# A change to a kernel

A Trainium2 kernel in Tile for eight cores. Each change is traced through the code before it is run; then its result is given, and at the end why.

## The inputs

From the reference program:

~~~python
D_MODEL = 1024
BATCH = 1
SEQ = 1024
DEPTH = 1
D_HEAD = 64
A_WIDTH = D_MODEL // 4
B_HEADS = (D_MODEL // 2) // D_HEAD
B_WIDTH = B_HEADS * D_HEAD
C_WIDTH = D_MODEL // 4
D_MIX = A_WIDTH + B_WIDTH + C_WIDTH
SPLIT_SIZES = (A_WIDTH, A_WIDTH, A_WIDTH,
               B_WIDTH, B_WIDTH, B_WIDTH,
               C_WIDTH, C_WIDTH)
IN_COLS = sum(SPLIT_SIZES)
DILATED_BRANCHES = ((128, 1), (512, 4), (2048, 16))
BLK = 128
NUM_BUCKETS = 32
MAX_DISTANCE = 2048
SHORT_CONV = 3
CONFORMER_CONV = 31
FFN_CONV = 3
D_FF = ((8 * D_MODEL // 3 + 127) // 128) * 128
EPS = 1e-6
NEG = -1e30
kernel_name = 'hybrid_shortconv_dilatedattn_conformer_trunk'
_drawn_inputs = setup_float32
def setup_float32(seed: int = 0) -> dict:
    key = jax.random.key(0)
    ks = jax.random.split(key, 20)
    f32 = jnp.float32
    def nrm(k, shape, scale):
        return jax.random.normal(k, shape, f32) * scale
    return {
        'x': nrm(ks[0], (BATCH, SEQ, D_MODEL), 1.0),
        'norm_mix_g': 1.0 + nrm(ks[1], (DEPTH, D_MODEL), 0.02),
        'w_in': nrm(ks[2], (DEPTH, D_MODEL, IN_COLS), D_MODEL ** -0.5),
        'conv_a_w': nrm(ks[3], (DEPTH, SHORT_CONV, A_WIDTH), SHORT_CONV ** -0.5),
        'conv_c_w': nrm(ks[4], (DEPTH, CONFORMER_CONV, C_WIDTH), CONFORMER_CONV ** -0.5),
        'conv_c_b': nrm(ks[5], (DEPTH, C_WIDTH), 0.02),
        'ln_c_g': 1.0 + nrm(ks[6], (DEPTH, C_WIDTH), 0.02),
        'ln_c_b': nrm(ks[7], (DEPTH, C_WIDTH), 0.02),
        'out_norm_g': 1.0 + nrm(ks[8], (DEPTH, D_MIX), 0.02),
        'w_out': nrm(ks[9], (DEPTH, D_MIX, D_MODEL), D_MIX ** -0.5),
        'norm_ffn_g': 1.0 + nrm(ks[10], (DEPTH, D_MODEL), 0.02),
        'w_up': nrm(ks[11], (DEPTH, D_MODEL, 2 * D_FF), D_MODEL ** -0.5),
        'conv_f_w': nrm(ks[12], (DEPTH, FFN_CONV, 2 * D_FF), FFN_CONV ** -0.5),
        'w_down': nrm(ks[13], (DEPTH, D_FF, D_MODEL), D_FF ** -0.5),
        'rel_bias': nrm(ks[14], (NUM_BUCKETS, B_HEADS), 0.5),
        'final_g': 1.0 + nrm(ks[15], (D_MODEL,), 0.02),
    }
def setup_float32(seed=0):
    import zlib
    import numpy as np
    out = dict(_drawn_inputs(seed))
    spreads = {}
    factors = {'conv_c_b': 3.675,
     'ln_c_g': 5.919,
     'ln_c_b': 7.292,
     'out_norm_g': 3.947,
     'norm_ffn_g': 5.157,
     'final_g': 2.867}
    for name, (base, spread) in spreads.items():
        noise = np.random.default_rng([zlib.crc32(name.encode()), seed]).standard_normal(out[name].shape)
        drawn = base * np.exp(spread * noise) if base else spread * noise
        out[name] = __import__('jax').numpy.asarray(drawn.astype(out[name].dtype))
    for name, factor in factors.items():
        out[name] = (out[name] * factor).astype(out[name].dtype)
    return out
def setup_inputs():
    return {k: jnp.asarray(v).astype(jnp.bfloat16) for k, v in setup_float32(0).items()}
~~~

## The kernel

This version passes the check below. Parts that the changes do not touch are left out, as marked.

~~~python
import math
import ml_dtypes
import numpy as np
import concourse.bass as bass
import concourse.tile as tile
from concourse import mybir
from concourse.libnrt import PhysicalAddress, get_dma_mask_from_physical, logical_to_physical_core_id
BF = mybir.dt.bfloat16
F32 = mybir.dt.float32
AF = mybir.ActivationFunctionType
ALU = mybir.AluOpType
AX = mybir.AxisListType
NEG = -1e30
EPS = 1e-6
S = 1024
D = 1024
DFF = 2816
L1, L3 = 383, 255
def input_shard_spec():
    return {}
def _bucket(dist):
    d = np.maximum(dist, 1).astype(np.float32)
    large = 16 + (np.log(d / np.float32(16)) / np.float32(math.log(128.0)) * np.float32(16)).astype(np.int32)
    large = np.minimum(large, 31)
    return np.where(dist < 16, dist, large)
# ... lines 26 to 46 left out
def _consts():
    ident = np.eye(128, dtype=np.float32)
    p = np.arange(128)
    i32 = (p[:, None] % 32 == np.arange(32)[None]).astype(np.float32)
    i16 = (p[:, None] % 16 == np.arange(16)[None]).astype(np.float32)
    m2 = (p[:, None] // 32 == np.arange(4)[None]).astype(np.float32)
    m3 = (p[:, None] // 16 == np.arange(8)[None]).astype(np.float32)
    return np.concatenate(
        [ident, -ident[::-1], i32, i16, m2, m3], axis=1
    ).astype(ml_dtypes.bfloat16)
def kernel(tc, ins, outs):
# ... lines 58 to 72 left out
    scr = nc.dram_tensor("c_scr", [1, ohw], BF)
    I32 = mybir.dt.int32
    scv = nc.dram_tensor("c_scv", [S, 64], BF)
    pid = nc.sync.partition_id()
    from contextlib import ExitStack
    with ExitStack() as st:
# ... lines 79 to 82 left out
        early = early_cm.enter_context(tc.sbuf_pool(name="early", bufs=1))
        def PS(shape, dt=F32, name="ps"):
            return psum.tile(shape, dt, name=name, tag="ps")
        MS = mybir.EngineType
        ms1 = ExitStack()
        ms1.enter_context(tc.manual_schedule(engines={MS.PE, MS.Activation, MS.DVE, MS.Pool, MS.SP}))
        rb = pool.tile([33, 1], BF, name="rb")
        nc.vector.memset(rb[32:33, :], 1.0)
        xts = []
        xT = early.tile([128, 8, 32 + S], BF, name="xT")
        vec = early.tile([70, 128], BF, name="vec")
        vecb = early.tile([28, 128], BF, name="vecb")
        cfl = pool.tile([44, 3, 128], BF, name="cf")
        VO = {}
        rows = [0, 0]
        def vrow(eng, which, nm, src, n):
            t = (vec, vecb)[which]
            r = rows[which]
            eng.dma_start(out=t[r : r + n, :], in_=src)
            VO[nm] = (which, r)
            rows[which] += n
        wqkv = early.tile([128, 8, 192], BF, name="wqkv")
        oht = early.tile([33, ohw], BF, name="oht")
        idn = pool.tile([128, 316], BF, name="idn")
        A23 = early.tile([128, 1552], BF, name="A23")
        ident = idn[:, 0:128]
        nflip = idn[:, 128:256]
        i32, i16, mk2, mk3 = idn[:, 256:288], idn[:, 288:304], idn[:, 304:308], idn[:, 308:316]
        A2 = A23[:, 0:512].rearrange("p (r q) -> p r q", r=4)
        A3 = A23[:, 512:1536].rearrange("p (r q) -> p r q", r=8)
        def load_x(i):
            xt = early.tile([128, D], BF, name="xt", tag="xt", bufs=8)
            nc.sync.dma_start(out=xt[:], in_=x[128 * i : 128 * i + 128, :])
            xts.append(xt)
# ... lines 117 to 126 left out
        def load_wqkv(j):
            nc.sync.dma_start(
                out=wqkv[:, :, 64 * j : 64 * j + 64],
                in_=w_in[:, :, bass.ds(pid * 64 + 768 + 512 * j, 64)],
            )
# ... lines 132 to 136 left out
        hmask = pool.tile([128, 1], F32, name="hmask")
        nc.sync.dma_start(out=hmask[:], in_=hm_t[bass.ds(pid, 1), :].rearrange("a p -> p a"))
        Rr = early.tile([128, 32 + S], F32, name="Rr")
        ones = pool.tile([128, 4, 128], BF, name="ones")
# ... lines 141 to 144 left out
        one1 = pool.tile([128, 1], F32, name="one1")
# ... lines 146 to 149 left out
        oT = [psacc.tile([128, 512], F32, name=f"oT{i}") for i in range(2)]
        def warm(n):
            wt = PS([128, 512], name="warm")
            for _ in range(n):
                nc.tensor.matmul(wt[:], lhsT=ones[:, 3, :], rhs=ones[:].rearrange("p a b -> p (a b)"), start=True, stop=True, skip_group_check=True)
        w_c = early.tile([128, 8, 512], BF, name="w_c")
        w_a = early.tile([128, 8, 768], BF, name="w_a")
        dg = early.tile([128, 62, 128], BF, name="dg")
        P1 = early.tile([128, 8, 256], BF, name="P1")
        P2a = early.tile([128, 4, 256], BF, name="P2a")
        P2b = early.tile([128, 4, 128], BF, name="P2b")
        P3 = early.tile([128, 8, 128], BF, name="P3")
        PT = [early.tile([128, 8, 128], BF, name=f"PT{i}") for i in range(5)]
        qa = early.tile([65, S], BF, name="qa")
        ka = early.tile([65, S], BF, name="ka")
        dr = early.tile([65, 1024], BF, name="dr")
        num = early.tile([64, 1024], BF, name="num")
        Vb = []
        for b in range(3):
            vb = early.tile([128, 8, 128], BF, name=f"V{b}")
# ... lines 170 to 173 left out
        onec = pool.tile([128, 3], BF, name="onec")
# ... lines 175 to 177 left out
        gate = pool.tile([64, 2], BF, name="gate")
        ysend = pool.tile([64, 8, 130], BF, name="ysend")
        yrecv = pool.tile([128, 8, 130], BF, name="yrecv")
        nc.vector.memset(ysend[:, 0, 0:2], 0.0)
        mhalf = pool.tile([128, 4], F32, name="mhalf")
        nc.gpsimd.memset(mhalf[:], -0.5)
        cmat = pool.tile([128, 2, 128], BF, name="cmat")
        nc.gpsimd.memset(cmat[:, 1, :], -1.0 / 256)
        warm(4)
        gfin = pool.tile([128, D], BF, name="gfin")
        gfr = early.tile([1, D], BF, name="gfr")
        wup01 = pool.tile([128, 2, 8, 2, 256], BF, name="wup01", tag="gather")
        wup = []
        def load_wup(t, c):
            for hf in range(2):
                o = hf * DFF + 256 * c
                nc.sync.dma_start(out=t[:, :, hf, :], in_=w_up[:, :, o : o + 256])
            wup.append(t)
        vecT = [pool.tile([128, 70], F32, name="vecT"), pool.tile([128, 28], F32, name="vecTb")]
        def vtrans(which):
            n = rows[which]
            vps = PS([128, n], BF, name="vps")
            nc.tensor.transpose(vps[:], (vec, vecb)[which][0:n, :], ident[0:n, 0:n])
            nc.vector.tensor_copy(vecT[which][:, 0:n], vps[:])
        def V(nm, i=0):
            w, r = VO[nm]
            return vecT[w][:, r + i : r + i + 1]
        ss = pool.tile([128, 8], F32, name="ss")
        rs = pool.tile([128, 8], F32, name="rs")
        rsb = pool.tile([128, 2, 8], BF, name="rsb")
        junk = early.tile([128, D], BF, name="junk")
        junkv = early.tile([128, D], BF, name="junkv")
        id32 = early.tile([128, 128], BF, name="id32")
        def xtile(i):
            tp = PS([128, 8, 128], BF, name="tp")
            for k in range(8):
                nc.tensor.transpose(tp[:, k, :], xts[i][:, 128 * k : 128 * k + 128], ident)
            if i == 1:
                nc.vector.scalar_tensor_tensor(
                    junkv[:], xts[i][:], 1.0, xts[i][:], op0=ALU.mult, op1=ALU.mult, accum_out=ss[:, i : i + 1]
                )
            else:
                nc.scalar.activation(junk[:], xts[i][:], AF.Square, accum_out=ss[:, i : i + 1])
            nc.vector.tensor_copy(xT[:, :, 32 + 128 * i : 160 + 128 * i], tp[:])
        def rstd(n):
            g = slice(4 * n, 4 * n + 4)
            nc.gpsimd.tensor_scalar(rs[:, g], ss[:, g], D * EPS, None, op0=ALU.add)
            nc.gpsimd.tensor_tensor(rs[:, g], rs[:, g], mhalf[:], op=ALU.pow)
            nc.gpsimd.tensor_copy(rsb[:, 0, g], rs[:, g])
            nc.gpsimd.tensor_tensor(rsb[:, 1, g], rs[:, g], rsb[:, 0, g], op=ALU.subtract)
        def rows_of_rstd(n):
            rp = PS([128, 4, 128], name="rrp")
            for j in range(4):
                for w in range(2):
                    nc.tensor.matmul(
                        rp[:, j, :],
                        lhsT=rsb[:, w, 4 * n + j : 4 * n + j + 1].to_broadcast([128, 128]),
                        rhs=id32[:],
                        start=(w == 0),
                        stop=(w == 1),
                    )
            return Rr[:, 32 + 512 * n : 544 + 512 * n], rp[:].rearrange("p j q -> p (j q)")
        zps = {}
        def zqk(n, lo=0, hi=8):
            xs = slice(32 + 512 * n, 544 + 512 * n)
            if lo == 0:
                zps[n] = PS([128, 512], name="zqk")
            for k in range(lo, hi):
                nc.tensor.matmul(zps[n][:], lhsT=wqkv[:, k, 0:128], rhs=xT[:, k, xs], start=(k == 0), stop=(k == 7))
        def zv(i):
            for k in range(8):
                nc.tensor.matmul(
                    zvp[i // 4][:, i % 4, :], lhsT=xT[:, k, 32 + 128 * i : 160 + 128 * i], rhs=wqkv[:, k, 128:192], start=(k == 0), stop=(k == 7)
                )
        def evac(n):
            sl = slice(512 * n, 512 * n + 512)
            xs = slice(32 + 512 * n, 544 + 512 * n)
            nc.vector.scalar_tensor_tensor(qa[0:64, sl], zps[n][0:64, :], -0.125, Rr[0:64, xs], op0=ALU.mult, op1=ALU.mult)
            nc.vector.tensor_tensor(ka[0:64, sl], zps[n][64:128, :], Rr[64:128, xs], op=ALU.mult)
# ... lines 257 to 267 left out
        bvt = early.tile([128, nb], BF, name="bvt")
        nc.vector.tensor_copy(bvt[:], bp[:])
        xtile(3)
        dga = 0
        def dgs(n, eng=nc.gpsimd):
            nonlocal dga
            for i in range(dga, dga + n):
                h, j = i // 31, i % 31
                eng.tensor_scalar(dg[:, 2 * j + h, :], ident, V("cc", 2 * j + h), 0.5, op0=ALU.mult, op1=ALU.mult)
            dga += n
        dgs(6)
        rstd(0)
        dgs(6)
        bq = PS([nb, 128], BF, name="bq")
        nc.tensor.transpose(bq[:], bvt[:], ident)
        bvec = early.tile([nb, 128], BF, name="bvec")
        nc.vector.tensor_copy(bvec[:], bq[:])
        nc.scalar.dma_start(out=scr[:, :].rearrange("o (b p) -> (o b) p", p=128), in_=bvec[:])
        T12 = early.tile([128, 2, 256], BF, name="T12")
        T3 = early.tile([128, 128], BF, name="T3")
# ... lines 288 to 296 left out
        woa = early.tile([128, 2, D], BF, name="woa")
        wob = early.tile([128, 4, D], BF, name="wob")
        woc = early.tile([128, 2, D], BF, name="woc")
# ... lines 300 to 306 left out
        for k in range(8):
            w = wqkv[:, k, 0:128]
            nc.vector.tensor_scalar(w, w, V("g_mix", k), None, op0=ALU.mult)
        xtile(6)
        xtile(7)
        nc.scalar.copy(*rr0)
        for lo, n, w, src in ((0, 4, 4, i32), (512, 8, 8, i16)):
            nc.vector.tensor_copy(
                A23[:, lo : lo + 129 * n].rearrange("p (r c) -> p r c", c=129)[:, :, 0:128:w],
                src.unsqueeze(1).to_broadcast([128, n, 128 // w]),
            )
        dgs(5, nc.vector)
        rstd(1)
        rs32 = pool.tile([128, 8], F32, name="rs32")
# ... lines 321 to 332 left out
        zvp = [PS([128, 4, 64], name="zv") for _ in range(2)]
        def vevac(lo, hi):
            nc.vector.tensor_tensor(
                Vb[0][:, lo:hi, 0:64], zvp[lo // 4][:], rs32[:, lo:hi].unsqueeze(2).to_broadcast([128, hi - lo, 64]), op=ALU.mult
            )
# ... lines 338 to 340 left out
        pact = nc.scalar.partition_id() * 128
        pdve = nc.vector.partition_id() * 128
        ppool = nc.gpsimd.partition_id() * 128
        hTo = early.tile([128, 8, 160], BF, name="hTo")
        xTo = pool.tile([128, 8, 130], BF, name="xTo")
        for k in range(8):
            nc.scalar.activation(hTo[:, k, :], xT[:, k, bass.ds(pact, 160)], AF.Copy, scale=V("g_mix", k))
        A2T = early.tile([128, 4, 128], BF, name="A2T")
        A3T = early.tile([128, 8, 128], BF, name="A3T")
# ... lines 350 to 354 left out
        ro = pool.tile([128, 160], BF, name="ro")
        nc.gpsimd.tensor_copy(ro[:], Rr[:, bass.ds(ppool, 160)])
        nc.gpsimd.tensor_tensor(hTo[:], hTo[:], ro[:].unsqueeze(1).to_broadcast([128, 8, 160]), op=ALU.mult)
        dgs(62 - dga)
        u = pool.tile([128, 2, 160], BF, name="u")
        late_sig = []
        def cproj(h):
            cp = oT[h][:, 0:320].rearrange("p (j t) -> p j t", j=2)
            for j in (1, 0):
                for k in range(8):
                    c = 256 * j + 128 * h
                    nc.tensor.matmul(cp[:, j, :], lhsT=w_c[:, k, c : c + 128], rhs=hTo[:, k, :], start=(k == 0), stop=(k == 7))
            th = pool.tile([128, 160], F32, name=f"sig{h}")
            def act():
                nc.scalar.activation(th[:], cp[:, 1, :], AF.Tanh, scale=0.5)
            if h == 0:
                act()
            else:
                late_sig.append(act)
            return lambda: nc.vector.scalar_tensor_tensor(u[:, h, :], th[:], 1.0, cp[:, 0, :], op0=ALU.add, op1=ALU.mult)
        asb = pool.tile([128, 2, 3, 132], BF, name="asb")
        aps = {}
        def aproj(h, js):
            if js[0] == 0:
                aps[h] = PS([128, 3, 132], name="ap")
            ap = aps[h]
            for j in js:
                c = 256 * j + 128 * h
                for k in range(8):
                    nc.tensor.matmul(ap[:, j, :], lhsT=w_a[:, k, c : c + 128], rhs=hTo[:, k, 28:160], start=(k == 0), stop=(k == 7))
            if js[-1] == 2:
                nc.scalar.copy(asb[:, h, :, :], ap[:])
# ... lines 387 to 391 left out
        nm = pool.tile([128, 24], F32, name="nm")
        m2 = nm[:, 8:16].rearrange("p (n r) -> p n r", n=2)
        def score(dst, q, k, bias):
            nc.tensor.matmul(dst, lhsT=q, rhs=k, start=True, stop=False)
            nc.tensor.matmul(dst, lhsT=nflip, rhs=bias, start=False, stop=True)
        def rmin(dst, src):
            nc.vector.tensor_reduce(dst, src, axis=AX.X, op=ALU.min)
        def ex(dst, src, c):
            nc.scalar.activation(dst, src, AF.Exp, bias=nm[:, c : c + 1], scale=-1.0)
        def qb(n):
            return q64[:, 128 * n : 128 * n + 128]
        def g1(n):
            sp = PS([128, 2, 256], name="sp")
            for j in range(2):
                score(sp[:, j, :], qb(n + j), k64[:, 128 * (n + j - 1) : 128 * (n + j + 1)], T1)
            rmin(nm[:, n : n + 2], sp[:])
            return sp
        def g1e():
            sp = PS([128, 512], name="sp")
            score(sp[:, 0:256], qb(7), k64[:, 768:1024], T1)
            score(sp[:, 256:384], qb(0), k64[:, 0:128], T1[:, 128:256])
            rmin(nm[:, 7:8], sp[:, 0:256])
            rmin(nm[:, 0:1], sp[:, 256:384])
            return sp
        def g2(rr):
            sp = PS([128, 2, 256], name="sp")
            for j in range(2):
                r = 2 * rr + j
                score(sp[:, j, :], q4[:, r, 128:256], k4[:, r, :], T2)
            rmin(m2[:, 1, 2 * rr : 2 * rr + 2], sp[:])
            for j in range(2):
                r = 2 * rr + j
                ex(P2a[:, r, :], sp[:, j, :], 12 + r)
        def g2e():
            sp = PS([128, 4, 128], name="sp")
            for r in range(4):
                score(sp[:, r, :], q4[:, r, 0:128], k4[:, r, 0:128], T2[:, 128:256])
            rmin(m2[:, 0, :], sp[:])
            for r in range(4):
                ex(P2b[:, r, :], sp[:, r, :], 8 + r)
        def g3(h):
            sp = PS([128, 4, 128], name="sp")
            for j in range(4):
                i = 4 * h + j
                score(sp[:, j, :], q8[:, i, :], k8[:, i, :], T3)
            rmin(nm[:, 16 + 4 * h : 20 + 4 * h], sp[:])
            for j in range(4):
                i = 4 * h + j
                ex(P3[:, i, :], sp[:, j, :], 16 + i)
        uc = pool.tile([128, 2, 130], BF, name="uc")
        cps = []
        def conv(h, lo, hi):
            if lo == 0:
                cps.append(PS([128, 130], name="cvp"))
            for j in range(lo, hi):
                nc.tensor.matmul(cps[h][:], lhsT=dg[:, 2 * j + h, :], rhs=u[:, h, j : j + 130], start=(j == 0), stop=(j == 30))
            if hi == 31:
                nc.scalar.activation(uc[:, h, :], cps[h][:], AF.Identity, bias=V("cb", h))
# ... lines 450 to 468 left out
        mpb = PS([128, 112], name="mp")
        mp, bs = mpb[:, 0:16], mpb[:, 16:112]
        X2 = pool.tile([128, 4, 2, 4], BF, name="X2")
        nc.vector.tensor_tensor(
# ... lines 473 to 479 left out
        X3 = pool.tile([128, 8, 8], BF, name="X3")
# ... lines 481 to 485 left out
        )
        def wobg(eng, h):
            if eng is nc.scalar:
                eng.mul(wob[:, h, :], wob[:, h, :], V("go", 2 + h))
            else:
                eng.tensor_scalar(wob[:, h, :], wob[:, h, :], V("go", 2 + h), None, op0=ALU.mult)
        s1s = [g1(1), g1(3)]
        s1s.append(g1(5))
        s1s.append(g1e())
        for r in range(4):
            nc.tensor.matmul(mp[:, 0:8], lhsT=A2[:, r, :], rhs=X2[:, r, :, :], start=(r == 0), stop=(r == 3))
        for i in range(8):
            nc.tensor.matmul(mp[:, 8:16], lhsT=A3[:, i, :], rhs=X3[:, i, :], start=(i == 0), stop=(i == 7))
        u0 = cproj(0)
        vtrans(1)
        mj = pool.tile([128, 8], BF, name="mj")
        nc.vector.tensor_copy(mj[:], mp[:, 0:8])
        nc.vector.tensor_tensor(mj[:], mp[:, 8:16], mj[:], op=ALU.min)
        nc.vector.tensor_tensor(mj[:], mj[:], nm[:, 0:8], op=ALU.min)
        nc.vector.tensor_copy(nm[:, 0:8], mj[:])
        u0()
        def ex1(lo, hi):
            for n in range(lo, hi):
                ex(P1[:, n, :], s1s[(n - 1) // 2][:, (n - 1) % 2, :], n)
# ... lines 510 to 513 left out
        for i in range(8):
            nc.tensor.matmul(bs[:, 32 + 8 * i : 40 + 8 * i], lhsT=A3T[:, i, :], rhs=mj[:], start=True, stop=True)
        u1 = cproj(1)
        wt = pool.tile([128, 24], F32, name="wt")
        bx = pool.tile([128, 96], F32, name="bx")
# ... lines 519 to 534 left out
        nc.vector.tensor_tensor(wt[:, 8:24], wt[:, 8:24], nm[:, 8:24], op=ALU.subtract)
        nc.scalar.activation(wt[:, 8:24], wt[:, 8:24], AF.Exp)
        late_sig[0]()
        ex1(4, 7)
        ex(P1[:, 7, :], s1s[3][:, 0:256], 7)
        first = [True, True]
        def pv(bank, dst, v, p, last=False):
            nc.tensor.matmul(dst, lhsT=v, rhs=p, start=first[bank], stop=last, skip_group_check=True)
            first[bank] = False
        o4 = [t[:].rearrange("p (s r) -> p r s", r=4) for t in oT]
        o8 = [t[:].rearrange("p (s r) -> p r s", r=8) for t in oT]
        def wscale(t, c):
            nc.vector.tensor_scalar(t, t, wt[:, c : c + 1], None, op0=ALU.mult)
        def tr(g, blocks, eng):
            tp = PS([128, 8, 128], BF, name="ptp")
            for i, b in enumerate(blocks):
                nc.tensor.transpose(tp[:, i, :], b, ident)
            n = len(blocks)
            (nc.vector.tensor_copy if eng else nc.scalar.copy)(PT[g][:, 0:n, :], tp[:, 0:n, :])
        b1 = [(n, j) for n in range(8) for j in range(2) if n + j]
        def pv1(g, bl):
            for i, (n, j) in enumerate(bl):
                pv(n // 4, oT[n // 4][:, 128 * (n % 4) : 128 * (n % 4) + 128], Vb[0][:, n - 1 + j, :], PT[g][:, i, :])
        conv(0, 0, 8)
        for r in range(4):
            wscale(P2a[:, r, :], 12 + r)
        for r in range(4):
            wscale(P2b[:, r, :], 8 + r)
        u1()
        tr(0, [P1[:, n, 128 * j : 128 * j + 128] for n, j in b1[:7]], 0)
        conv(0, 8, 14)
        tr(2, [P2a[:, r, 128 * j : 128 * j + 128] for r in range(4) for j in range(2)], 0)
        for i in range(8):
            wscale(P3[:, i, :], 16 + i)
        tr(3, [P2b[:, r, :] for r in range(4)], 0)
        pv1(0, b1[:7])
        tr(4, [P3[:, i, :] for i in range(8)], 1)
        tr(1, [P1[:, n, 128 * j : 128 * j + 128] for n, j in b1[7:]], 1)
        conv(0, 14, 18)
        for r in range(4):
            for j in range(2):
                pv(1, o4[1][:, r, :], Vb[1][:, 2 * r + j, :], PT[2][:, 2 * r + j, :])
        for r in range(4):
            pv(0, o4[0][:, r, :], Vb[1][:, 2 * r, :], PT[3][:, r, :])
        conv(0, 18, 24)
        pv1(1, b1[7:])
        for bk in range(2):
            for i in range(8):
                pv(bk, o8[bk][:, i, :], Vb[2][:, i, :], PT[4][:, i, 64 * bk : 64 * bk + 64], last=(i == 7))
        for h in range(4):
            wobg(nc.vector, h)
        goch = pool.tile([128, 2], F32, name="goch")
        lbh = pool.tile([128, 2], F32, name="lbh")
# ... lines 588 to 591 left out
        ya = pool.tile([128, 2, 130], BF, name="ya")
        yaf = pool.tile([128, 2, 130], F32, name="yaf")
        ah = pool.tile([128, 2, 132], F32, name="ah")
        ta = [pool.tile([128, 130], F32, name=f"ta{h}") for h in range(2)]
        def apath(h):
            nc.gpsimd.tensor_tensor(ah[:, h, :], asb[:, h, 2, :], asb[:, h, 0, :], op=ALU.mult)
            nc.vector.tensor_scalar(ta[h][:], ah[:, h, 0:130], V("ca", h), None, op0=ALU.mult)
            for j in (1, 2):
                nc.vector.scalar_tensor_tensor(ta[h][:], ah[:, h, j : j + 130], V("ca", 2 * j + h), ta[h][:], op0=ALU.mult, op1=ALU.add)
            nc.vector.tensor_tensor(yaf[:, h, :], asb[:, h, 1, 2:132], ta[h][:], op=ALU.mult)
        mid = pool.tile([2, 2], BF, name="mid")
        nc.vector.tensor_scalar(mid[:], ident[0:2, 0:2], hmask[0:2, :], None, op0=ALU.mult)
        def row_rstd(nm, sq, n, col, po, halo=None):
            st_ = po[:, 140:142]
            for c, t in ((0, 2), (1, 0)):
                for h in range(n):
                    nc.tensor.matmul(st_[:, c : c + 1], lhsT=sq[:, h, t : t + 128], rhs=onec[:, col : col + 1], start=(h == 0), stop=(h == n - 1))
            yield
            r_ = pool.tile([128, 2], BF, name=nm + "r")
            sb_ = pool.tile([128, 2], F32, name=nm + "b")
            nc.scalar.activation(sb_[:], st_, AF.Copy, bias=EPS)
            nc.gpsimd.tensor_tensor(r_[:], sb_[:], mhalf[:, 0:2], op=ALU.pow)
            yield
            nc.tensor.matmul(po[:, 2:130], lhsT=r_[:, 0:1].to_broadcast([128, 128]), rhs=ident, start=True, stop=True)
            nc.tensor.matmul(po[:, 0:2], lhsT=r_[0:2, 1:2].to_broadcast([2, 128]), rhs=halo if halo is not None else ident[0:2, 0:2], start=True, stop=True)
            yield po[:, 0:130]
        def cpath():
            cen = PS([128, 2, 130], name="cen")
            for h in range(2):
                for g in range(2):
                    nc.tensor.matmul(cen[:, h, :], lhsT=cmat[:, 0, :] if g == h else cmat[:, 1, :], rhs=uc[:, g, :], start=(g == 0), stop=(g == 1))
            sq2 = pool.tile([128, 2, 130], BF, name="sq2")
            nc.scalar.activation(sq2[:], cen[:], AF.Square)
            dc = pool.tile([128, 2, 130], F32, name="dc")
            for h in range(2):
                nc.vector.tensor_scalar(dc[:, h, :], cen[:, h, :], V("lg", h), None, op0=ALU.mult)
            nc.vector.tensor_copy(yrecv[64:128, 0:8:2, :], yrecv[0:64, 1:8:2, :])
            yield
            r = row_rstd("rc", sq2, 2, 0, misc[0][:, 0:256])
            next(r)
            next(r)
            yield
            rc = next(r)
            du = pool.tile([128, 2, 130], F32, name="du")
            nc.vector.tensor_tensor(du[:], dc[:], rc.unsqueeze(1).to_broadcast([128, 2, 130]), op=ALU.mult)
            ec = pool.tile([128, 2, 130], F32, name="ec")
            for h in range(2):
                nc.scalar.activation(ec[:, h, :], du[:, h, :], AF.Tanh, scale=0.5, bias=lbh[:, h : h + 1])
                nc.vector.tensor_scalar(du[:, h, :], du[:, h, :], V("lb", h), None, op0=ALU.add)
            yield
            nc.vector.scalar_tensor_tensor(du[:], ec[:], 1.0, du[:], op0=ALU.add, op1=ALU.mult)
            sqc = pool.tile([128, 2, 130], BF, name="sqc")
            nc.scalar.activation(sqc[:], du[:], AF.Square)
            yield
            r = row_rstd("rd", sqc, 2, 2, misc[1][:, 0:256])
            next(r)
            next(r)
            yield
            rd = next(r)
            for h in range(2):
                nc.vector.scalar_tensor_tensor(yc[:, h, :], du[:, h, :], goch[:, h : h + 1], rd, op0=ALU.mult, op1=ALU.mult)
            yield
        yc = pool.tile([128, 2, 130], BF, name="yc")
        cgen = cpath()
        rdb = pool.tile([128, 8], BF, name="rden")
        dps = PS([128, 8], name="dps")
        nc.vector.tensor_copy(dr[64:65, 0:512], oT[0][64:65, :])
        nc.scalar.copy(dr[64:65, 512:1024], oT[1][64:65, :])
        nc.scalar.copy(num[:, 0:512], oT[0][0:64, :])
        nc.scalar.copy(num[:, 512:1024], oT[1][0:64, :])
        conv(0, 24, 31)
        conv(1, 0, 4)
        nc.vector.tensor_copy(xTo[:], xT[:, :, bass.ds(pdve + 30, 130)])
        for bk in range(2):
            for j in range(4):
                n = 4 * bk + j
                nc.tensor.matmul(dps[:, n : n + 1], lhsT=dr[64:65, 128 * n : 128 * n + 128], rhs=ones[64:65, 3, 0:1], start=True, stop=True)
        with nc.allow_low_precision("the product is rounded to bf16"):
            nc.vector.reciprocal(rdb[:], dps[:])
        conv(1, 4, 9)
        for bk in range(2):
            rps = PS([64, 4, 128], name="rps")
            for j in range(4):
                n = 4 * bk + j
                nc.tensor.matmul(rps[:, j, :], lhsT=rdb[:, n : n + 1].to_broadcast([128, 64]), rhs=ident, start=True, stop=True)
            nc.vector.tensor_tensor(
                ysend[:, 4 * bk : 4 * bk + 4, 2:130],
                rps[:],
                num[:, 512 * bk : 512 * bk + 512].rearrange("p (s t) -> p s t", s=4),
                op=ALU.mult,
            )
        nc.vector.tensor_copy(ysend[:, 1:8, 0:2], ysend[:, 0:7, 128:130])
        groups = [list(range(8))]
        with tc.collective(replica_groups=groups, shared_outs=[yrecv[0:64]], sems=1) as cc:
            (recv,) = cc.sems
            inc = cc.remote_dma_broadcast_einops(yrecv[0:64], ysend[:], remote_sem=recv, rearrange="R p S f -> S p R f")
            cc.wait_inc(recv, inc, acquire=[yrecv[0:64]])
        misc = [psacc.tile([128, 512], F32, name=f"oT{i}") for i in range(2)]
        def mslices(m0):
            nm = min(3, 8 - m0)
            return nm, slice(m0, m0 + nm), [slice(128 * m, 128 * m + 128) for m in range(m0, m0 + nm)]
        x2b = pool.tile([128, 8, 130], F32, name="x2p")
        x2T = pool.tile([128, 8, 130], BF, name="x2T")
        sqf = pool.tile([128, 8, 130], BF, name="sqf")
        xg = pool.tile([128, 8, 130], BF, name="xg")
        rbn = pool.tile([128, 130], F32, name="rbn")
        sqb = pool.tile([128, 4, 130], BF, name="sqb")
        sq3 = pool.tile([128, 2, 130], BF, name="sq3")
        cfT = pool.tile([128, 3, 44], F32, name="cfT")
        opb = {}
        def outb(m0):
            nm, mt, mc = mslices(m0)
            op = opb[m0] = PS([128, nm, 130], name="op")
            for j in range(nm):
                for h in range(4):
                    nc.tensor.matmul(op[:, j, :], lhsT=wob[:, h, mc[j]], rhs=yrecv[:, 2 * h, :], start=(h == 0), stop=(h == 3))
        rbg = row_rstd("rb", sqb, 4, 1, misc[0][:, 256:512])
        ra = row_rstd("ra", sq3, 2, 0, PS([128, 256], name="rap"))
        conv(1, 9, 31)
        next(cgen)
        aproj(0, [0, 1])
        next(cgen)
        aproj(0, [2])
        nc.scalar.activation(sqb[:], yrecv[:, 0:8:2, :], AF.Square)
        aproj(1, [0])
        next(cgen)
        aproj(1, [1, 2])
        next(cgen)
        next(rbg)
        next(rbg)
        apath(0)
        next(cgen)
        outb(0)
        apath(1)
        outb(3)
        nc.scalar.activation(sq3[:], yaf[:], AF.Square)
        rb_ = next(rbg)
        nc.scalar.copy(rbn[:], rb_)
        outb(6)
        for m0 in (0, 3, 6):
            nm_, mt, mc = mslices(m0)
            nc.vector.tensor_tensor(x2b[:, mt, :], opb[m0][:], rbn[:].unsqueeze(1).to_broadcast([128, nm_, 130]), op=ALU.mult)
        next(cgen)
        cfps = PS([128, 3, 64], BF, name="cfps")
        for j in range(3):
            nc.tensor.transpose(cfps[:, j, 0:44], cfl[:, j, :], ident[0:44, 0:44])
        nc.scalar.copy(cfT[:], cfps[:, :, 0:44])
        next(ra)
        next(ra)
        warm(4)
        rap = next(ra)
        for h in range(2):
            nc.vector.scalar_tensor_tensor(ya[:, h, :], yaf[:, h, :], V("go", h), rap[:], op0=ALU.mult, op1=ALU.mult)
# ... lines 745 to 767 left out
        def load_wdn(c):
            t = late.tile([128, 2, D], BF, name=f"wdn{c}")
            nc.sync.dma_start(out=t[:], in_=w_down[:, 2 * c : 2 * c + 2, :])
            wdn.append(t)
        nc.sync.dma_start(out=gate[:], in_=ysend[:, 1, 0:2])
        for c in range(2, 11):
            t = late.tile([128, 8, 2, 256], BF, name=f"wup{c}")
# ... lines 775 to 779 left out
        h2T = pool.tile([128, 8, 130], BF, name="h2T")
        rfs = pool.tile([128, 130], F32, name="rfs_sb")
        gT = late.tile([128, 22, 128], BF, name="gT")
        wk = st.enter_context(tc.sbuf_pool(name="wk", bufs=4))
        def upmm(m, src):
            up = PS([128, 2, 130], name="up")
            for j in range(2):
                for k in range(8):
                    nc.tensor.matmul(up[:, j, :], lhsT=wup[m // 2][:, k, j, 128 * (m % 2) : 128 * (m % 2) + 128], rhs=src[:, k, :], start=(k == 0), stop=(k == 7))
            return up
# ... lines 790 to 792 left out
        NE = 3
# ... lines 794 to 800 left out
        dn = [psacc.tile([128, 512], F32, name=f"oT{i}") for i in range(2)]
        def down(m, hs=(0, 1)):
            for h in hs:
                nc.tensor.matmul(
                    dn[h][:],
                    lhsT=gT[:, m, :],
                    rhs=wdn[m // 2][:, m % 2, 512 * h : 512 * h + 512],
                    start=False,
                    stop=(m == 21),
                    skip_group_check=True,
                )
        def glu(m, a, b):
            sg = wk.tile([128, 128], F32, name="sg", tag="sg")
            nc.scalar.activation(sg[:], a[:], AF.Silu)
            nc.gpsimd.tensor_tensor(gT[:, m, :], sg[:], b[:], op=ALU.mult)
        LAG = 8
        for m in range(22):
            if m < NE:
                up = wk.tile([128, 2, 130], F32, name="upn", tag="upn", bufs=3)
# ... lines 820 to 834 left out
            for j in range(2):
                t = wk.tile([128, 128], F32, name=f"t{j}", tag=f"t{j}")
# ... lines 837 to 856 left out
        fs = pool.tile([128, 4], F32, name="fs")
        jk = late.tile([128, 512], BF, name="jk")
# ... lines 859 to 864 left out
        NP = 4
        W = D // NP
        hs = [slice(W * h, W * h + W) for h in range(NP)]
        obs = []
        for h in range(NP):
            ob = late.tile([128, W], BF, name=f"ob{h}")
# ... lines 871 to 873 left out
        oall = pool.tile([128, 8, D], BF, name="oall", tag="gather")
        with tc.collective(replica_groups=groups, shared_outs=[oall[:]], sems=NP) as cc:
            for arm in tc.SwitchCoreId([mybir.EngineType.Pool], n=128):
# ... lines 877 to 889 left out
                else:
                    cc.wait_entry_barrier(synchronizes=[oall[:]])
                    n = sum(bin(get_dma_mask_from_physical(phys[r], phys[0])).count("1") for r in range(1, 8))
                    for h in range(NP):
                        cc.wait_inc(cc.sems[h], n, acquire=[oall[:, :, hs[h]]])
        with tc.If(pid == 0):
            for h in range(NP):
# ... lines 897 to 902 left out
~~~

## The check

Each version is built for the chip and then run in the instruction-level simulator with its race detector on. The run must end, and the outputs must be finite and agree with the reference within bounds. A version can fail by a data race, a semaphore race, a deadlock, NaN or inf, wrong values, a read of memory that it has not written, or a refusal by the build. The simulator fills memory that was never written with NaN and refuses most reads of bytes that still belong to an earlier tile. Tile gives a tile its slot at its first write; tiles of one tag take their slots in the order in which the code first writes them, while other ready work may be reordered; a deadlock over slots is found when the kernel is built. The race detector takes semaphore waits and drains, with what follows from them, as order. Queue order serves between TensorE's matmuls and transposes, except in the row-tile case below; on another engine it does not order a compute instruction's write after an earlier compute instruction's read, whatever the distance. It also counts as data races, when nothing orders them, two engines on one PSUM bank and 32-partition quadrant, reads included; two matmuls from different row tiles of one tiling mode into one bank and quadrant; and two Pool instructions in which different Q7 cores both read or both write the same 16 partitions, the cores being counted from each operand's start partition. A wait on an engine's compute instruction covers its earlier compute instructions. Most reads of SBUF or PSUM bytes last written under another tensor's name are refused, padding included.

## Change 1, to the kernel above

~~~diff
--- before.py
+++ after.py
@@ -162,8 +162,6 @@
         PT = [early.tile([128, 8, 128], BF, name=f"PT{i}") for i in range(5)]
         qa = early.tile([65, S], BF, name="qa")
         ka = early.tile([65, S], BF, name="ka")
-        dr = early.tile([65, 1024], BF, name="dr")
-        num = early.tile([64, 1024], BF, name="num")
         Vb = []
         for b in range(3):
             vb = early.tile([128, 8, 128], BF, name=f"V{b}")
@@ -269,10 +267,13 @@
         nc.vector.tensor_copy(bvt[:], bp[:])
         xtile(3)
         dga = 0
+        NT = 22
+        cch = pool.tile([128, 62], F32, name="cch")
+        nc.vector.tensor_scalar(cch[:], vecT[0][:, VO["cc"][1] : VO["cc"][1] + 62], 0.5, None, op0=ALU.mult)
         def dgs(n, eng=nc.gpsimd):
             nonlocal dga
             for i in range(dga, dga + n):
-                h, j = i // 31, i % 31
+                h, j = i // NT, i % NT
                 eng.tensor_scalar(dg[:, 2 * j + h, :], ident, V("cc", 2 * j + h), 0.5, op0=ALU.mult, op1=ALU.mult)
             dga += n
         dgs(6)
@@ -355,23 +356,18 @@
         ro = pool.tile([128, 160], BF, name="ro")
         nc.gpsimd.tensor_copy(ro[:], Rr[:, bass.ds(ppool, 160)])
         nc.gpsimd.tensor_tensor(hTo[:], hTo[:], ro[:].unsqueeze(1).to_broadcast([128, 8, 160]), op=ALU.mult)
-        dgs(62 - dga)
+        dgs(2 * NT - dga)
         u = pool.tile([128, 2, 160], BF, name="u")
-        late_sig = []
-        def cproj(h):
+        def cproj(h, j):
             cp = oT[h][:, 0:320].rearrange("p (j t) -> p j t", j=2)
-            for j in (1, 0):
-                for k in range(8):
-                    c = 256 * j + 128 * h
-                    nc.tensor.matmul(cp[:, j, :], lhsT=w_c[:, k, c : c + 128], rhs=hTo[:, k, :], start=(k == 0), stop=(k == 7))
-            th = pool.tile([128, 160], F32, name=f"sig{h}")
-            def act():
-                nc.scalar.activation(th[:], cp[:, 1, :], AF.Tanh, scale=0.5)
-            if h == 0:
-                act()
-            else:
-                late_sig.append(act)
-            return lambda: nc.vector.scalar_tensor_tensor(u[:, h, :], th[:], 1.0, cp[:, 0, :], op0=ALU.add, op1=ALU.mult)
+            for k in range(8):
+                c = 256 * j + 128 * h
+                nc.tensor.matmul(cp[:, j, :], lhsT=w_c[:, k, c : c + 128], rhs=hTo[:, k, :], start=(k == 0), stop=(k == 7))
+        ths = [pool.tile([128, 160], F32, name=f"sig{h}") for h in range(2)]
+        def csig(h):
+            nc.scalar.activation(ths[h][:], oT[h][:, 160:320], AF.Tanh, scale=0.5)
+        def cglu(h):
+            nc.vector.scalar_tensor_tensor(u[:, h, :], ths[h][:], 1.0, oT[h][:, 0:160], op0=ALU.add, op1=ALU.mult)
         asb = pool.tile([128, 2, 3, 132], BF, name="asb")
         aps = {}
         def aproj(h, js):
@@ -390,6 +386,7 @@
         q8 = q64.rearrange("p (s r) -> p r s", r=8)
         k8 = k64.rearrange("p (s r) -> p r s", r=8)
         nm = pool.tile([128, 24], F32, name="nm")
+        sm = pool.tile([128, 24], F32, name="sm")
         m2 = nm[:, 8:16].rearrange("p (n r) -> p n r", n=2)
         def score(dst, q, k, bias):
             nc.tensor.matmul(dst, lhsT=q, rhs=k, start=True, stop=False)
@@ -397,7 +394,7 @@
         def rmin(dst, src):
             nc.vector.tensor_reduce(dst, src, axis=AX.X, op=ALU.min)
         def ex(dst, src, c):
-            nc.scalar.activation(dst, src, AF.Exp, bias=nm[:, c : c + 1], scale=-1.0)
+            nc.scalar.activation(dst, src, AF.Exp, bias=nm[:, c : c + 1], scale=-1.0, accum_out=sm[:, c : c + 1])
         def qb(n):
             return q64[:, 128 * n : 128 * n + 128]
         def g1(n):
@@ -440,13 +437,21 @@
                 ex(P3[:, i, :], sp[:, j, :], 16 + i)
         uc = pool.tile([128, 2, 130], BF, name="uc")
         cps = []
+        cacc = pool.tile([128, 2, 130], F32, name="cacc")
         def conv(h, lo, hi):
             if lo == 0:
                 cps.append(PS([128, 130], name="cvp"))
             for j in range(lo, hi):
-                nc.tensor.matmul(cps[h][:], lhsT=dg[:, 2 * j + h, :], rhs=u[:, h, j : j + 130], start=(j == 0), stop=(j == 30))
-            if hi == 31:
-                nc.scalar.activation(uc[:, h, :], cps[h][:], AF.Identity, bias=V("cb", h))
+                nc.tensor.matmul(cps[h][:], lhsT=dg[:, 2 * j + h, :], rhs=u[:, h, j : j + 130], start=(j == 0), stop=(j == NT - 1))
+        def conv_pool(h):
+            for j in range(NT, 31):
+                w = cch[:, 2 * j + h : 2 * j + h + 1]
+                if j == NT:
+                    nc.gpsimd.tensor_scalar(cacc[:, h, :], u[:, h, j : j + 130], w, None, op0=ALU.mult)
+                else:
+                    nc.gpsimd.scalar_tensor_tensor(cacc[:, h, :], u[:, h, j : j + 130], w, cacc[:, h, :], op0=ALU.mult, op1=ALU.add)
+        def conv_end(h):
+            nc.vector.scalar_tensor_tensor(uc[:, h, :], cps[h][:], V("cb", h), cacc[:, h, :], op0=ALU.add, op1=ALU.add)
         g2(0)
         for i in range(4, 8):
             zv(i)
@@ -466,7 +471,7 @@
             load_wup(wup01[:, c], c)
         g2(1)
         g2e()
-        mpb = PS([128, 112], name="mp")
+        mpb = PS([128, 128], name="mp")
         mp, bs = mpb[:, 0:16], mpb[:, 16:112]
         X2 = pool.tile([128, 4, 2, 4], BF, name="X2")
         nc.vector.tensor_tensor(
@@ -491,19 +496,24 @@
                 eng.tensor_scalar(wob[:, h, :], wob[:, h, :], V("go", 2 + h), None, op0=ALU.mult)
         s1s = [g1(1), g1(3)]
         s1s.append(g1(5))
+        cproj(0, 1)
+        cproj(0, 0)
         s1s.append(g1e())
+        cproj(1, 1)
+        csig(0)
+        vtrans(1)
         for r in range(4):
             nc.tensor.matmul(mp[:, 0:8], lhsT=A2[:, r, :], rhs=X2[:, r, :, :], start=(r == 0), stop=(r == 3))
         for i in range(8):
             nc.tensor.matmul(mp[:, 8:16], lhsT=A3[:, i, :], rhs=X3[:, i, :], start=(i == 0), stop=(i == 7))
-        u0 = cproj(0)
-        vtrans(1)
+        cproj(1, 0)
         mj = pool.tile([128, 8], BF, name="mj")
         nc.vector.tensor_copy(mj[:], mp[:, 0:8])
         nc.vector.tensor_tensor(mj[:], mp[:, 8:16], mj[:], op=ALU.min)
         nc.vector.tensor_tensor(mj[:], mj[:], nm[:, 0:8], op=ALU.min)
         nc.vector.tensor_copy(nm[:, 0:8], mj[:])
-        u0()
+        cglu(0)
+        conv_pool(0)
         def ex1(lo, hi):
             for n in range(lo, hi):
                 ex(P1[:, n, :], s1s[(n - 1) // 2][:, (n - 1) % 2, :], n)
@@ -513,7 +523,6 @@
             nc.tensor.matmul(bs[:, 8 * r : 8 * r + 8], lhsT=A2T[:, r, :], rhs=mj[:], start=True, stop=True)
         for i in range(8):
             nc.tensor.matmul(bs[:, 32 + 8 * i : 40 + 8 * i], lhsT=A3T[:, i, :], rhs=mj[:], start=True, stop=True)
-        u1 = cproj(1)
         wt = pool.tile([128, 24], F32, name="wt")
         bx = pool.tile([128, 96], F32, name="bx")
         nc.vector.tensor_tensor(
@@ -534,7 +543,7 @@
         nc.vector.tensor_reduce(wt[:, 16:24], bx[:, 32:96].rearrange("p (t g) -> p t g", g=8), axis=AX.X, op=ALU.add)
         nc.vector.tensor_tensor(wt[:, 8:24], wt[:, 8:24], nm[:, 8:24], op=ALU.subtract)
         nc.scalar.activation(wt[:, 8:24], wt[:, 8:24], AF.Exp)
-        late_sig[0]()
+        csig(1)
         ex1(4, 7)
         ex(P1[:, 7, :], s1s[3][:, 0:256], 7)
         first = [True, True]
@@ -557,32 +566,80 @@
                 pv(n // 4, oT[n // 4][:, 128 * (n % 4) : 128 * (n % 4) + 128], Vb[0][:, n - 1 + j, :], PT[g][:, i, :])
         conv(0, 0, 8)
         for r in range(4):
-            wscale(P2a[:, r, :], 12 + r)
+            wscale(P2b[:, r, :], 8 + r)
+        sw = pool.tile([128, 16], F32, name="sw")
+        nc.vector.tensor_tensor(sw[:], sm[:, 8:24], wt[:, 8:24], op=ALU.mult)
+        Y2 = pool.tile([128, 4, 2, 4], BF, name="Y2")
+        nc.vector.tensor_tensor(
+            Y2[:],
+            sw[:, 0:8].rearrange("p (n r) -> p r n", n=2).unsqueeze(3).to_broadcast([128, 4, 2, 4]),
+            mk2.unsqueeze(1).unsqueeze(1).to_broadcast([128, 4, 2, 4]),
+            op=ALU.mult,
+        )
+        Y3 = pool.tile([128, 8, 8], BF, name="Y3")
+        nc.vector.tensor_tensor(
+            Y3[:], sw[:, 8:16].unsqueeze(2).to_broadcast([128, 8, 8]), mk3.unsqueeze(1).to_broadcast([128, 8, 8]), op=ALU.mult
+        )
+        cglu(1)
+        conv_pool(1)
+        tr(0, [P1[:, n, 128 * j : 128 * j + 128] for n, j in b1[:7]], 1)
+        ds = mpb[:, 112:128]
         for r in range(4):
-            wscale(P2b[:, r, :], 8 + r)
-        u1()
-        tr(0, [P1[:, n, 128 * j : 128 * j + 128] for n, j in b1[:7]], 0)
-        conv(0, 8, 14)
-        tr(2, [P2a[:, r, 128 * j : 128 * j + 128] for r in range(4) for j in range(2)], 0)
+            nc.tensor.matmul(ds[:, 0:8], lhsT=A2[:, r, :], rhs=Y2[:, r, :, :], start=(r == 0), stop=(r == 3))
+        for i in range(8):
+            nc.tensor.matmul(ds[:, 8:16], lhsT=A3[:, i, :], rhs=Y3[:, i, :], start=(i == 0), stop=(i == 7))
+        conv(0, 8, 16)
+        tr(3, [P2b[:, r, :] for r in range(4)], 0)
+        for r in range(4):
+            nc.scalar.mul(P2a[:, r, :], P2a[:, r, :], wt[:, 12 + r : 13 + r])
+        den = pool.tile([128, 8], F32, name="den")
+        rdb = pool.tile([128, 8], BF, name="rden")
+        nc.vector.tensor_tensor(den[:], ds[:, 0:8], sm[:, 0:8], op=ALU.add)
+        nc.vector.tensor_tensor(den[:], ds[:, 8:16], den[:], op=ALU.add)
+        with nc.allow_low_precision("the product is rounded to bf16"):
+            nc.vector.reciprocal(rdb[:], den[:])
         for i in range(8):
             wscale(P3[:, i, :], 16 + i)
-        tr(3, [P2b[:, r, :] for r in range(4)], 0)
         pv1(0, b1[:7])
+        conv(0, 16, NT)
+        rrow = early.tile([64, 2, 512], F32, name="rrow")
+        for bk in range(2):
+            rps = PS([64, 4, 128], name="rps")
+            for j in range(4):
+                n = 4 * bk + j
+                nc.tensor.matmul(rps[:, j, :], lhsT=rdb[:, n : n + 1].to_broadcast([128, 64]), rhs=ident, start=True, stop=True)
+            nc.scalar.copy(rrow[:, bk, :], rps[:].rearrange("p j t -> p (j t)"))
+        for r in range(4):
+            pv(0, o4[0][:, r, :], Vb[1][:, 2 * r, :], PT[3][:, r, :])
+        tr(1, [P1[:, n, 128 * j : 128 * j + 128] for n, j in b1[7:]], 0)
         tr(4, [P3[:, i, :] for i in range(8)], 1)
-        tr(1, [P1[:, n, 128 * j : 128 * j + 128] for n, j in b1[7:]], 1)
-        conv(0, 14, 18)
+        tr(2, [P2a[:, r, 128 * j : 128 * j + 128] for r in range(4) for j in range(2)], 1)
+        conv(1, 0, 8)
+        pv1(1, b1[7:])
+        def pv3(bk):
+            for i in range(8):
+                pv(bk, o8[bk][:, i, :], Vb[2][:, i, :], PT[4][:, i, 64 * bk : 64 * bk + 64], last=(i == 7))
+        def ysnd(bk):
+            nc.vector.tensor_tensor(
+                ysend[:, 4 * bk : 4 * bk + 4, 2:130],
+                oT[bk][0:64, :].rearrange("p (s t) -> p s t", s=4),
+                rrow[:, bk, :].rearrange("p (s t) -> p s t", s=4),
+                op=ALU.mult,
+            )
+        pv3(0)
+        ysnd(0)
         for r in range(4):
             for j in range(2):
                 pv(1, o4[1][:, r, :], Vb[1][:, 2 * r + j, :], PT[2][:, 2 * r + j, :])
-        for r in range(4):
-            pv(0, o4[0][:, r, :], Vb[1][:, 2 * r, :], PT[3][:, r, :])
-        conv(0, 18, 24)
-        pv1(1, b1[7:])
-        for bk in range(2):
-            for i in range(8):
-                pv(bk, o8[bk][:, i, :], Vb[2][:, i, :], PT[4][:, i, 64 * bk : 64 * bk + 64], last=(i == 7))
+        pv3(1)
+        ysnd(1)
+        nc.vector.tensor_copy(ysend[:, 1:8, 0:2], ysend[:, 0:7, 128:130])
+        conv_end(0)
+        conv(1, 8, NT)
+        conv_end(1)
         for h in range(4):
             wobg(nc.vector, h)
+        nc.vector.tensor_copy(xTo[:], xT[:, :, bass.ds(pdve + 30, 130)])
         goch = pool.tile([128, 2], F32, name="goch")
         lbh = pool.tile([128, 2], F32, name="lbh")
         o = VO["lb"][1]
@@ -627,7 +684,7 @@
                 nc.vector.tensor_scalar(dc[:, h, :], cen[:, h, :], V("lg", h), None, op0=ALU.mult)
             nc.vector.tensor_copy(yrecv[64:128, 0:8:2, :], yrecv[0:64, 1:8:2, :])
             yield
-            r = row_rstd("rc", sq2, 2, 0, misc[0][:, 0:256])
+            r = row_rstd("rc", sq2, 2, 0, misc[1][:, 0:256])
             next(r)
             next(r)
             yield
@@ -653,34 +710,6 @@
             yield
         yc = pool.tile([128, 2, 130], BF, name="yc")
         cgen = cpath()
-        rdb = pool.tile([128, 8], BF, name="rden")
-        dps = PS([128, 8], name="dps")
-        nc.vector.tensor_copy(dr[64:65, 0:512], oT[0][64:65, :])
-        nc.scalar.copy(dr[64:65, 512:1024], oT[1][64:65, :])
-        nc.scalar.copy(num[:, 0:512], oT[0][0:64, :])
-        nc.scalar.copy(num[:, 512:1024], oT[1][0:64, :])
-        conv(0, 24, 31)
-        conv(1, 0, 4)
-        nc.vector.tensor_copy(xTo[:], xT[:, :, bass.ds(pdve + 30, 130)])
-        for bk in range(2):
-            for j in range(4):
-                n = 4 * bk + j
-                nc.tensor.matmul(dps[:, n : n + 1], lhsT=dr[64:65, 128 * n : 128 * n + 128], rhs=ones[64:65, 3, 0:1], start=True, stop=True)
-        with nc.allow_low_precision("the product is rounded to bf16"):
-            nc.vector.reciprocal(rdb[:], dps[:])
-        conv(1, 4, 9)
-        for bk in range(2):
-            rps = PS([64, 4, 128], name="rps")
-            for j in range(4):
-                n = 4 * bk + j
-                nc.tensor.matmul(rps[:, j, :], lhsT=rdb[:, n : n + 1].to_broadcast([128, 64]), rhs=ident, start=True, stop=True)
-            nc.vector.tensor_tensor(
-                ysend[:, 4 * bk : 4 * bk + 4, 2:130],
-                rps[:],
-                num[:, 512 * bk : 512 * bk + 512].rearrange("p (s t) -> p s t", s=4),
-                op=ALU.mult,
-            )
-        nc.vector.tensor_copy(ysend[:, 1:8, 0:2], ysend[:, 0:7, 128:130])
         groups = [list(range(8))]
         with tc.collective(replica_groups=groups, shared_outs=[yrecv[0:64]], sems=1) as cc:
             (recv,) = cc.sems
@@ -705,40 +734,39 @@
             for j in range(nm):
                 for h in range(4):
                     nc.tensor.matmul(op[:, j, :], lhsT=wob[:, h, mc[j]], rhs=yrecv[:, 2 * h, :], start=(h == 0), stop=(h == 3))
-        rbg = row_rstd("rb", sqb, 4, 1, misc[0][:, 256:512])
+        rbg = row_rstd("rb", sqb, 4, 1, misc[0][:, 0:256])
         ra = row_rstd("ra", sq3, 2, 0, PS([128, 256], name="rap"))
-        conv(1, 9, 31)
+        aproj(0, [0])
         next(cgen)
-        aproj(0, [0, 1])
+        aproj(0, [1, 2])
         next(cgen)
-        aproj(0, [2])
-        nc.scalar.activation(sqb[:], yrecv[:, 0:8:2, :], AF.Square)
         aproj(1, [0])
         next(cgen)
+        nc.scalar.activation(sqb[:], yrecv[:, 0:8:2, :], AF.Square)
         aproj(1, [1, 2])
-        next(cgen)
         next(rbg)
         next(rbg)
+        next(cgen)
         apath(0)
         next(cgen)
         outb(0)
+        rb_ = next(rbg)
+        nc.scalar.copy(rbn[:], rb_)
         apath(1)
         outb(3)
         nc.scalar.activation(sq3[:], yaf[:], AF.Square)
-        rb_ = next(rbg)
-        nc.scalar.copy(rbn[:], rb_)
+        next(cgen)
         outb(6)
+        next(ra)
+        next(ra)
         for m0 in (0, 3, 6):
             nm_, mt, mc = mslices(m0)
             nc.vector.tensor_tensor(x2b[:, mt, :], opb[m0][:], rbn[:].unsqueeze(1).to_broadcast([128, nm_, 130]), op=ALU.mult)
-        next(cgen)
         cfps = PS([128, 3, 64], BF, name="cfps")
         for j in range(3):
             nc.tensor.transpose(cfps[:, j, 0:44], cfl[:, j, :], ident[0:44, 0:44])
         nc.scalar.copy(cfT[:], cfps[:, :, 0:44])
-        next(ra)
-        next(ra)
-        warm(4)
+        warm(2)
         rap = next(ra)
         for h in range(2):
             nc.vector.scalar_tensor_tensor(ya[:, h, :], yaf[:, h, :], V("go", h), rap[:], op0=ALU.mult, op1=ALU.mult)
~~~

### Trace

1. Hunks in order.
- `dr`, `num` leave pool `early` (2048 bytes per partition each).
- `NT = 22`; new `cch` holds half the `cc` weights; `dgs` indexes modulo `NT`.
- `cproj` is split by `j`; `csig`, `cglu` replace the closures (banks `oT[0]`, `oT[1]`).
- `sm` is added; `ex` gains `accum_out`.
- `conv` stops at tap 21; `conv_pool`, `conv_end`, `cacc` are added.
- `mpb` grows to 128 columns; `ds` is columns 112:128.
- The order of `g1e`, `cproj`, `vtrans(1)` and `mp` changes.
- `sw`, `Y2`, `Y3`, `den`, `rrow` form the denominator; `pv`, `tr` are reordered and `ysnd` reads `oT`.
- `rc` moves to `misc[1]`, `rb` to `misc[0][:, 0:256]`; the old denominator block goes; the tail is reordered.

2. Does `cch` read the right bytes? It takes `vecT[0][:, o:o+62]`, F32. `vec` has 70 rows and `vecb` 28, so 62 rows of `cc` fit only in `vec`. `dgs(6)` already reads `V("cc", 0)` just below, from the same tile. Column `2*j + h` is at most 61. Index and factor 0.5 match the matrices.

3. `dgs`: i=0 gives h=0, j=0, slot 0; i=21 gives slot 42; i=22 gives h=1, j=0, slot 1; i=43 gives slot 43. `conv(0,...)` reads even slots to 42, `conv(1,...)` odd slots to 43. Printed early calls total 17; others may be left out. Could they pass 44? Then i=44 gives h=2, j=0, slot 2 with `V("cc", 2)`, the same contents as h=0, j=1. Harmless either way.

4. Conv split. PE taps for h=0 are 0..7, 8..15, 16..21; for h=1, 0..7, 8..21. `start` is at 0 and `stop` at 21, each in its own `cvp` bank. Pool adds taps 22..30, with last slice `u[:, h, 30:160]`, inside 160. Tap 22 is `tensor_scalar`, so `cacc` is written before it is read. `conv_end` forms `(cps + cb) + cacc`, one PSUM input on VectorE.

5. Does Pool race on `cacc`? Each step reads what the previous one wrote, so Tile puts a wait on that instruction. That wait covers the write after the earlier read too. All operands start at partition 0, so each Q7 core stays on its own partitions, and none is in PSUM. Is `nc.gpsimd.scalar_tensor_tensor` accepted? The Trainium skill does not say; other Pool operations here are `tensor_scalar`, `tensor_tensor`, `tensor_copy` and `memset`. This remains a build risk without a line against it.

6. `cproj` banks. `cproj(0, 1)` fills `oT[0][:, 160:320]`, then `cproj(0, 0)` fills 0:160. The second `start` clears bits of a finished group only; the Trainium skill's PSUM page says the data stays. `csig(0)` on ScalarE follows both through the tile's dependencies, and `cglu(0)` needs `ths[0]`, so the two readers of the bank are ordered. Bank 1 runs likewise: `cproj(1, 0)` before `csig(1)`, then `cglu(1)`. `pv` enters bank 0 after `cglu(0)` and bank 1 after `cglu(1)`.

7. Do all `sm` columns get written? `g2` gives 12..15, `g2e` 8..11, `g3` 16..23; `ex1` and the printed `ex(..., 7)` cover their n. The line for n=0 is left out, as are the `g3` calls. `ex1` cannot handle n=0, since the index `(0 - 1) // 2` is -1 with a three-dimensional subscript on the flat `g1e` tile. The verdict does not rest on guessing otherwise. The sums are fp32 row sums of the exponentials, 256 or 128 keys, the same rows `pv` consumes.

8. Is the combined denominator right? `wt[:, 8:24]` rescales local sums to the shared minimum; P1 already uses the shared `nm[:, 0:8]`. `sw` column 4n+r goes to `Y2[p, r, n, c]`, masked by p//32 == c. A2's stride 129 puts a one at [p, r, 4(p%32)+r]. Query 512n+4p+r lies in block 4n+p//32 at 4(p%32)+r, which is `ds[:, 4n+c]`. For p=33, r=1, n=1: query 645, block 5, offset 5; the formula gives block 4+1, offset 4+1. Branch 3 with 129 and 8: query 8p+i, block p//16, offset 8(p%16)+i; p=17, i=2 gives 138, block 1, offset 10. Correct. Y2 in bf16 rounds by a fraction of a percent, similar to `rdb`.

9. `mpb` is 512 bytes, within one bank. `ds` matmuls need Y2, which needs `wt`, which follows the `bs` reads; the bank has no open group or unfinished reader then. `den` uses one PSUM and one SBUF input each time.

10. Could `wscale` in place spoil sums? `sm` is filled at `ex`, before P2b, P2a and P3 are scaled. `tr(2)` follows the ScalarE `mul` on P2a; `tr(4)` follows P3.

11. `pv` flags. Bank 0 starts with (n=0, j=1), bank 1 with (4, 0), `b1[7]`. Each first `start` clears the bank once; later matmuls overwrite clear columns and add to set ones. `pv3` ends at i=7. `ysnd(0)` reads bank 0 while PE uses bank 1. `rrow[:, bk, :]` comes from `rps` with out[m, q] = rdb[q, n], written for both bk before `ysnd`. It is [64, 2, 512] F32, 4096 bytes, equal to the removed pair. New `pool` tiles add roughly 1.7 KB; the total cannot be formed.

12. PS slots and cycles. Held together: four `s1s` tiles, `mpb`, then `cvp` after `vps` is copied. `tr(0)` takes a slot freed by `ex1`, whose ScalarE instructions precede it and wait on nothing later. DVE makes Y3 before the `tr(0)` copy, then `den`; PE runs `ds` before `rps`, which needs `rdb`. No cycle appears. The pool's `bufs` is left out; demand at this point resembles the old order.

13. Tail. `cgen` has six yields and six `next` calls. `sqb` follows the first `next(cgen)`, which fills `yrecv[64:128]`. `rc` then `rd` share `misc[1]`; `du` reads `rc` before `sqc` makes `rd` possible. Of `rb`, `rc` and `rd`, `rb` alone uses `misc[0]`, so no open groups of theirs mix. `misc` takes its slots after the `ysnd` reads. `aproj(0, [0])` creates `aps[0]`, and `[1, 2]` ends in the `asb` copy before `apath(0)`. Three `op` tiles and `rap` coexist, then `x2b` frees the `op` tiles before `cfps` matters.

14. `ysend[:, 1:8, 0:2]` is copied after both `ysnd`; `[:, 0, 0:2]` keeps its memset. All bytes sent are written.

15. No fault follows from the printed lines. The riskiest access is `sm` feeding `den`, closed by `ex` writing `sm[:, c : c + 1]` for every printed call. Remaining doubt lies in Pool's `scalar_tensor_tensor`, the hidden n=0 line and space. The forecast is a pass.

Verdict before the run: it passes the check (chance of passing: 80 in 100).

### Result

The version was refused by the build.

~~~text
ValueError: I-705: Engine Pool is invalid for TensorScalarPtr instruction. Must be DVE. A scalar_tensor_tensor runs only on the Vector engine (DVE), and the compiler refuses the program. Use nc.vector.scalar_tensor_tensor
~~~

## Trying a fix

Step 5 named this build risk. I-705's TensorScalarPtr on Pool is `nc.gpsimd.scalar_tensor_tensor` in the new `conv_pool`, its only printed Pool use. Taps 23 to 30 need operations Pool accepts: `tensor_scalar` into alternating fp32 scratch, then a `tensor_tensor` add. This keeps the nine taps on Pool.

~~~diff
--- before.py
+++ after.py
@@ -439,4 +439,5 @@
         cps = []
         cacc = pool.tile([128, 2, 130], F32, name="cacc")
+        ctap = early.tile([128, 2, 130], F32, name="ctap")
         def conv(h, lo, hi):
             if lo == 0:
@@ -450,5 +451,6 @@
                     nc.gpsimd.tensor_scalar(cacc[:, h, :], u[:, h, j : j + 130], w, None, op0=ALU.mult)
                 else:
-                    nc.gpsimd.scalar_tensor_tensor(cacc[:, h, :], u[:, h, j : j + 130], w, cacc[:, h, :], op0=ALU.mult, op1=ALU.add)
+                    nc.gpsimd.tensor_scalar(ctap[:, j % 2, :], u[:, h, j : j + 130], w, None, op0=ALU.mult)
+                    nc.gpsimd.tensor_tensor(cacc[:, h, :], cacc[:, h, :], ctap[:, j % 2, :], op=ALU.add)
         def conv_end(h):
             nc.vector.scalar_tensor_tensor(uc[:, h, :], cps[h][:], V("cb", h), cacc[:, h, :], op0=ALU.add, op1=ALU.add)
~~~

Both replacements are forms that Pool already runs in the passing kernel. Each add waits for the previous one through `cacc`, which orders the later rewrite of the same `ctap` half; all operands start at partition 0. `ctap` adds 1040 bytes per partition to `early`, whose total is not printed. The build stopped before any simulation, so the left-out n=0 exponential, slots, space and the reordered tail remain the risks. Chance of passing: 77 in 100.

The patched version passed the check.

The run confirms that the build accepts the split operations and that the simulated check passes with nine taps per half on Pool; the patched version was not run on a chip. The patch cures the fault for the check, removing all 16 refused calls. It gives up the fused multiply-add: 16 more Pool instructions and 1040 bytes of `ctap`. The alternation of its halves was not tested alone. The fix's account of that order is too broad in one place: the first add for `h` = 1 reads `cacc[:, 1, :]`, which the last add for `h` = 0 did not write. There the add's wait for its own product in `ctap` covers Pool's earlier instructions.

## Why change 1 failed

The rule comes from the message: a scalar_tensor_tensor runs only on the Vector engine. For each `h`, the loop reached it 8 times. Before the change, every printed use was `nc.vector.scalar_tensor_tensor`, and all 31 taps ran on TensorE. Per-partition operands as such are not barred from Pool: `dgs` already passes `V("cc", 2 * j + h)` to `nc.gpsimd.tensor_scalar`.

On a chip. The build refuses this version, so no program exists and nothing reaches a chip.

The trace in hindsight. Step 5 reached the place. It asked whether `nc.gpsimd.scalar_tensor_tensor` is accepted, saw that the other Pool operations are `tensor_scalar`, `tensor_tensor`, `tensor_copy` and `memset`, then left it as a build risk "without a line against it". Absence of a prohibition was taken as leave.

The printed code held a stronger hint: every printed use before the change, in `xtile`, `evac`, `cproj`, `apath`, `cpath` and the `ya` loop, is `nc.vector.scalar_tensor_tensor`, and no printed Pool call combines two tensors with a scalar. That is evidence, not proof.

Step 15 then misranked the risks: it named `sm` feeding `den` as the riskiest access, though that had been traced and the Pool call had not been closed. A doubt of this kind holds on every schedule and belonged first. Its statement that no fault follows from the printed lines was false, since the refused call is printed. The `cch` and `dgs` indices in steps 2 and 3 and the denominator arithmetic in step 8 hold, and the patched version passed with those lines unchanged.

To carry over. When a change moves arithmetic to Pool, check each operation's name and form against those the kernel already issues there; a scalar_tensor_tensor on `nc.gpsimd` is refused, although a `tensor_scalar` with a per-partition operand, as in `dgs`, is not.
